# A change to a kernel

A Trainium2 kernel in raw Bass. Each change is traced through the code before it is run; then its result is given, and at the end why.

## The inputs

From the reference program:

~~~python
D_MODEL = 1024
BATCH = 1
SEQ = 512
DEPTH = 2
GRID_W = 64
CTX_LEN = 256
POOL_W = 256
POOL_WINDOWS = (2, 4, 8, 16)
POOL_GROUP = POOL_W // len(POOL_WINDOWS)
CONV_W = 256
CONV_K = 31
DIFF_W = 256
DIFF_HEADS = 4
DIFF_DH = DIFF_W // (2 * DIFF_HEADS)
NA_W = 256
NA_HEADS = 4
NA_DH = NA_W // NA_HEADS
NA_ROWS = 8
NA_COLS = 16
D_MIX = POOL_W + CONV_W + DIFF_W + NA_W
D_FF = 2816
N_MOD = 9
ROPE_BASE = 10000.0
EPS = 1e-6
LN_EPS = 1e-5
Q_BLOCK = 128
NEG_INF = -1e30
OFF_POOL = 0
OFF_CONV = OFF_POOL + POOL_W
OFF_DIFF = OFF_CONV + 2 * CONV_W
OFF_NA = OFF_DIFF + 3 * DIFF_W
D_IN = OFF_NA + 3 * NA_W
kernel_name = "hybrid_parallel_mixer_dit_block"
_drawn_inputs = setup_inputs
def setup_inputs(seed: int = 0) -> dict:
    key = jax.random.key(seed)
    ks = jax.random.split(key, 23)
    nrm = lambda k, shape, s: jax.random.normal(k, shape, jnp.float32) * s
    L, D = DEPTH, D_MODEL
    return {
        'x': nrm(ks[0], (BATCH, SEQ, D), 1.0),
        'c': nrm(ks[1], (BATCH, D), 1.0),
        'ctx': nrm(ks[2], (BATCH, CTX_LEN, D), 1.0),
        'c_ctx': nrm(ks[3], (D,), 1.0),
        'w_mod': nrm(ks[4], (L, D, N_MOD * D), 0.5 * D ** -0.5),
        'b_mod': nrm(ks[5], (L, N_MOD * D), 0.02),
        'g_norm': 1.0 + nrm(ks[6], (L, 3, D), 0.1),
        'ffn_in': nrm(ks[7], (L, 2, D, 2 * D_FF), D ** -0.5),
        'ffn_out': nrm(ks[8], (L, 2, D_FF, D), D_FF ** -0.5),
        'w_in': nrm(ks[9], (L, D, D_IN), D ** -0.5),
        'w_out': nrm(ks[10], (L, D_MIX, D), D_MIX ** -0.5),
        'pool_w': nrm(ks[11], (L, len(POOL_WINDOWS), POOL_GROUP, POOL_GROUP), POOL_GROUP ** -0.5),
        'pool_scale': 1.0 + nrm(ks[12], (L, POOL_W), 0.1),
        'conv_dw': nrm(ks[13], (L, CONV_K, CONV_W), CONV_K ** -0.5),
        'conv_dw_b': nrm(ks[14], (L, CONV_W), 0.02),
        'conv_ln_g': 1.0 + nrm(ks[15], (L, CONV_W), 0.1),
        'conv_ln_b': nrm(ks[16], (L, CONV_W), 0.02),
        'conv_pw': nrm(ks[17], (L, CONV_W, CONV_W), CONV_W ** -0.5),
        'conv_pw_b': nrm(ks[18], (L, CONV_W), 0.02),
        'diff_lambda': nrm(ks[19], (L, 4, DIFF_DH), 0.1),
        'diff_subln_g': 1.0 + nrm(ks[20], (L, 2 * DIFF_DH), 0.1),
        'na_rpb': nrm(ks[21], (L, NA_HEADS, 2 * NA_ROWS - 1, 2 * NA_COLS - 1), 0.1),
        'g_final': 1.0 + nrm(ks[22], (D,), 0.1),
    }
def setup_inputs(seed=0):
    import zlib
    import numpy as np
    out = dict(_drawn_inputs(seed))
    spreads = {}
    factors = {'pool_scale': 2.944,
     'conv_dw_b': 8.0,
     'conv_ln_g': 3.703,
     'conv_ln_b': 23.158,
     'conv_pw_b': 8.0,
     'diff_lambda': 5.851,
     'diff_subln_g': 3.66,
     'na_rpb': 45.157}
    for name, (base, spread) in spreads.items():
        noise = np.random.default_rng([zlib.crc32(name.encode()), seed]).standard_normal(out[name].shape)
        drawn = base * np.exp(spread * noise) if base else spread * noise
        out[name] = jnp.asarray(drawn.astype(out[name].dtype))
    for name, factor in factors.items():
        out[name] = (out[name] * factor).astype(out[name].dtype)
    return out
~~~

## The kernel

This version passes the check below. Parts that the changes do not touch are left out, as marked.

~~~python
import math
import numpy as np
import concourse.bass as bass
from concourse import mybir
F32 = mybir.dt.float32
F32R = mybir.dt.float32r
ALU = mybir.AluOpType
ACT = mybir.ActivationFunctionType
AX_X = mybir.AxisListType.X
P = 128
D = 1024
LAYERS = 2
LAT = 512
CTX = 256
TOK = LAT + CTX
DC = D // P
# ... lines 17 to 19 left out
N_MOD = 9
# ... lines 21 to 30 left out
DH = 64
DIFF_DH = 32
# ... lines 33 to 59 left out
        self.name, self.layer, self.half, self.group = name, layer, half, group
        self.pairs, self.kc, self.tokens, self.first = pairs, kc, tokens, first
        self.next_kc = 0
        self.after_norm = name == "mix_in" or name == "up" and group == 0
def plan_phases():
    out, unit = [], 0
    def add(name, layer, half, group, pairs, kc, tokens):
# ... lines 67 to 72 left out
    for layer in range(LAYERS):
        last = layer == LAYERS - 1
        for half in range(2):
# ... lines 76 to 154 left out
class Tally:
    def __init__(self, engine, sems):
        self.engine, self.sems, self.n = engine, sems, {}
    def wait(self, name, more=1):
        self.n[name] = self.n.get(name, 0) + more
        self.engine.wait_ge(self.sems[name], self.n[name])
    def skip(self, name, more=1):
        self.n[name] = self.n.get(name, 0) + more
# ... lines 163 to 165 left out
def trunk(nc, xT, cond, w_mod, b_mod, gains, g_final, w_up, w_down, w_in, w_out, pool_w, conv_pw,
          conv_vec, conv_taps, lam_in, subln, rpb, consts, rope, pool_inv, masks, out):
    sems = {name: nc.alloc_semaphore(name) for name in SEMAPHORES}
    cursor = [((nc.sbuf_base + 31) // 32) * 32]
    def place(name, shape, dtype=F32, at=None):
        size = 4 * int(np.prod(shape[1:]))
        at = (at + 31) // 32 * 32 if at is not None else None
        if at is None:
            at = cursor[0]
            cursor[0] = at + (size + 31) // 32 * 32
        return nc.alloc_sbuf_tensor_at(name, shape, dtype, offset=at)
# ... lines 177 to 189 left out
    mod_vec = place("mod_vec", [P, 2, LAYERS * N_MOD * DC])
# ... lines 191 to 195 left out
    scale1 = place("scale1", [P, 2, DC])
    gates = place("gates", [P, 2, DC])
    eps_t = place("eps_t", [P, 2])
# ... lines 199 to 209 left out
    nmax = place("nmax", [P, 4])
    esum = place("esum", [P, 4])
# ... lines 212 to 217 stand in the diff
    sq = [place(f"sq{s}", [P, TOK]) for s in range(2)]
# ... lines 219 to 224 stand in the diff
    pool_sb = place("pool_sb", [P, WC, P], at=at_ssq + 4 * WC * W)
    at_y = cursor[0]
    y_hi = place("y_hi", [P, DC, TOK], F32R)
    y_lo = place("y_lo", [P, DC, TOK], F32R)
# ... lines 229 to 235 left out
    first_rows = [place(f"first_rows{i}", [P, 2 * MOD_COLS], at=at_y + c * 4 * TOK) for i, c in enumerate((DC - 1, 2 * DC - 1))]
# ... lines 237 to 261 left out
    ps = nc.alloc_psum_tensor("ps", [P, 8 * 512], F32)
# ... lines 263 to 265 left out
    roots = [turn[:, 0:LAT // 4], turn[:, LAT // 4:LAT // 2]]
    spread = [turn[:, LAT:2 * LAT], turn[:, LAT // 2:LAT]]
# ... lines 268 to 275 left out
    def halves(tokens):
        return ((0, LAT, 0), (LAT, TOK, 1)) if tokens == TOK else ((0, LAT // 2, 0), (LAT // 2, LAT, 0))
# ... lines 278 to 295 left out
    def mod_chunk(layer, i):
        return (layer * N_MOD + i) * DC
# ... lines 298 to 313 left out
    with nc.Block() as block:
        @block.sync
        def _(sp):
# ... lines 317 to 328 left out
            def stack_heads(layer):
                scored = scores_before(layer)
                per_head = diff_scores(layer) // HEADS
                for h in range(HEADS):
# ... lines 333 to 343 left out
                    for s in range(2):
                        c = h // 2
                        rows = slice(DIFF_DH * ((2 * h + s) % 4), DIFF_DH * ((2 * h + s) % 4) + DIFF_DH)
# ... lines 347 to 388 left out
        def _(pool):
# ... lines 390 to 412 left out
            def mixer(layer, mods_before):
                pool.wait_ge(sems["mod_step"], MOD_STEPS * (mods_before - MOD_FIRST))
                pool.dma_start(rope_t[:, :, :], rope).then_inc(sems["rope_tables"], 16)
                pool.wait_ge(sems["norm_sum"], 2 * (2 + 3 * layer))
# ... lines 417 to 422 left out
                pool.wait_ge(sems["y_lo"], y_count(layer, 1))
# ... lines 424 to 426 left out
                def step(instruction):
# ... lines 428 to 431 left out
                for c, inv in enumerate((act_buf, hid_buf)):
# ... lines 433 to 440 left out
                    if c == 0:
                        step(pool.tensor_tensor(pool_a[DH:P, 1:n - 1], pool_b[DH:P, 0:n - 2], pool_b[DH:P, 2:n], ALU.add))
                        halves = (pool_b, pool_a)
                    else:
# ... lines 445 to 447 left out
                        halves = (pool_b, pool_a)
                    for g, buf in enumerate(halves):
                        rows = slice(DH * g, DH * g + DH)
# ... lines 451 to 461 left out
                def mask_band(h, row):
# ... lines 463 to 465 left out
                    pool.tensor_tensor(bands[h][:, :, :], bands[h][:, :, :], m,
                                       (ALU.mult, ALU.add)[row]).then_inc(sems[("band_step", "band_ready")[row]], 1)
# ... lines 468 to 473 left out
                def qk_low(n_split, c):
                    pool.wait_ge(sems["qk_hi"], 4 * layer + n_split + 1)
                    w = TOK if c >= WC or layer < LAYERS - 1 else LAT
                    pool.tensor_tensor(qk_lo[:, c, 0:w], z[:, DIFF_Q + c, 0:w], qk_hi[c][:, 0:w].bitcast(F32),
                                       ALU.subtract).then_inc(sems["qk_lo"], 1)
                pool.wait_ge(sems["rope_done"], layer + 1)
                load_band(HEADS - 1)
                for k, (kind, h, tiles, ctx, last) in enumerate(attention_steps(layer < LAYERS - 1)):
# ... lines 482 to 494 left out
                    pool.tensor_tensor(e_sb[:, e, keys], e_sb[:, e, keys], factor, ALU.mult).then_inc(sems["half_scaled"], 1)
            def normalize(tokens):
                a, b, _ = halves(tokens)[1]
                norms[0] += 1
# ... lines 499 to 505 stand in the diff
            pool.wait_ge(sems[f"mod_first{MOD_FIRST - 1}"], 16)
            fetch_mod(MOD_FIRST, wait=False)
            fetched = MOD_FIRST + 1
            for n_phase, (p, (b0, n)) in enumerate(zip(PHASES, MOD_PLAN)):
# ... lines 510 to 524 left out
        def _(act):
            t = Tally(act, sems)
            def split_hi(p, i, s, ahead):
                kc = ahead
                if not kc:
# ... lines 530 to 532 left out
                act.activation(w_hi[s][:, 0:kc, :], raw[s][:, 0:kc, :], ACT.Copy).then_inc(sems["split_hi"], 1)
            def square(src, s, tokens, wait_buffer):
                if wait_buffer is not None:
                    act.wait_ge(sems["sum_squares"], wait_buffer)
                act.activation(sq[s][:, 0:tokens], src, ACT.Square).then_inc(sems["square"], 1)
            def root(tokens, half):
# ... lines 539 to 545 stand in the diff
                act.activation(rstd[:, a:b], spread[1][:, 0:b - a], ACT.Copy).then_inc(sems["rstd_copied"], 1)
# ... lines 547 to 567 stand in the diff
            def first_copy(j):
                t.wait("first_sum")
                if j >= 2:
                    act.wait_ge(sems["first_turn"], j - 1)
# ... lines 572 to 593 stand in the diff
            t.wait("const_rows", 3)
            t.wait("cond_silu")
            act.wait_ge(sems["first_pad"], 14)
            act.activation(cact_pad[:, :, 0:2], cact[:, :, :].rearrange("p t k -> p k t"), ACT.Copy).then_inc(sems["first_pad"], 1)
# ... lines 598 to 600 left out
            ssq_made[0] += DC - 1
            for s in range(2):
# ... lines 603 to 609 stand in the diff
            t.wait("inputs", 16 * 9)
            def up(p, mods):
                n = p.tokens
                h0 = hidden[0]
                pair0 = p.first // 2
                def body(i, ahead):
                    act.wait_ge(sems["unit_done"], 2 * i + (p.first + 1))
                    act.activation(like_unit(act_buf[:, 0:n], n, is_flat(p, i)), of_unit(0, n, is_flat(p, i)), ACT.Silu).then_inc(sems["slot_free0"], 1)
                    split_hi(p, i, 0, ahead)
                    split_hi(p, i, 1, ahead)
                    act.wait_ge(sems["slot_free1"], i + (pair0 + 1))
                    act.activation(h_hi[:, i, 0:n], hid_buf[:, 0:n], ACT.Copy).then_inc(sems["hidden_hi"], 1)
                act.wait_ge(sems["y_lo"], y_made[0])
                for a, b, _ in segments(p, mods):
# ... lines 624 to 629 left out
            def down(p, mods, squares):
                n = p.tokens
                pair0 = p.first // 2
                s0 = ssq_made[0]
                def body(i, ahead):
                    for s in range(2):
                        split_hi(p, i, s, ahead)
                        if squares:
                            act.wait_ge(sems[slot_free[s]], i + (pair0 + 1))
                            start = isinstance(i, int) and i == 0
                            square(x[:, 2 * i + s, 0:n], s, n, None if start else 2 * i + (s0 + s - 1))
                for a, b, _ in segments(p, mods):
# ... lines 642 to 645 left out
                    else:
                        with loop(act, a, b) as i:
                            body(i, p.kc)
            def down_last(p, norm):
                i, s0 = p.pairs - 1, ssq_made[0]
                (a0, b0, _), (a1, b1, _) = halves(p.tokens)
                for s in range(2):
                    t.wait("updated")
                    act.wait_ge(sems["sum_squares"], s0 + 2 * i + s - 1)
                    act.activation(sq[s][:, a0:b0], x[:, 2 * i + s, a0:b0], ACT.Square).then_inc(sems["square"], 1)
                root(p.tokens, 0)
                def second_square(s):
                    act.wait_ge(sems[slot_free[s]], p.first // 2 + i + 1)
                    act.activation(sq[s][:, a1:b1], x[:, 2 * i + s, a1:b1], ACT.Square).then_inc(sems["square"], 1)
                split_hi(p, i, 0, p.next_kc)
# ... lines 661 to 667 stand in the diff
                    if m < 2:
                        second_square(m)
# ... lines 670 to 678 stand in the diff
            def mix_in(p):
                def body(i, tokens, func, ahead):
# ... lines 681 to 685 left out
                for a, b, tokens in z_segments(p.layer):
                    func = ACT.Sigmoid if a == CONV_G // 2 else ACT.Copy
                    if b - a == 1:
                        body(a, tokens, func, p.kc if b < p.pairs else p.next_kc)
                    else:
                        with loop(act, a, b) as i:
                            body(i, tokens, func, p.kc)
            def mixer(layer):
# ... lines 694 to 697 left out
                def copy_values(k):
                    act.wait_ge(sems["v_turned"], layer * (TOK // P) + k + 1)
                    act.activation(v_sb[:, k, :], turn[:, 0:512], ACT.Copy).then_inc(sems["v_ready0"], 1)
                def qk_hi_part(c):
                    w = TOK if c >= WC else n
                    act.activation(qk_hi[c][:, 0:w], z[:, DIFF_Q + c, 0:w], ACT.Copy).then_inc(sems["qk_hi"], 1)
                def conv_squares():
                    act.wait_ge(sems["pool_d"], WC * (layer + 1))
                    for c in range(WC):
                        t.wait("conv_cent")
                        act.activation((act_buf, hid_buf)[c][:, 0:n], sq[c][:, 0:n], ACT.Square).then_inc(sems["conv_sq"], 1)
                def conv_root_and_pool():
                    t.wait("conv_var")
                    act.activation(rquad[:, 0:n // 4], outs[:, 0:n // 4], ACT.Sqrt, bias=eps_t[:, 1:2], scale=1.0 / W).then_inc(sems["conv_sqrt"], 1)
                    for c in range(WC):
                        t.wait("pool_mm")
                        act.activation(z[:, POOL_U + c, 0:n], (turn, outs)[c][:, 0:n], ACT.Identity,
                                       scale=cvecs[:, layer, 4, c:c + 1]).then_inc(sems["pool_out"], 1)
                def conv_silu():
                    for c in range(WC):
                        t.wait("conv_norm")
                        act.activation(sq[c][:, 0:n], sq[c][:, 0:n], ACT.Silu, bias=cvecs[:, layer, 2, c:c + 1],
                                       scale=cvecs[:, layer, 1, c:c + 1]).then_inc(sems["conv_act"], 1)
                def conv_bias(c):
                    t.wait("conv_pw")
                    act.activation(z[:, 2 * c, 0:n], outs[:, 0:n], ACT.Identity,
                                   bias=cvecs[:, layer, 3, c:c + 1]).then_inc(sems["conv_out"], 1)
# ... lines 725 to 739 left out
                def exponentials(k, s):
                    kind, h, tiles, ctx, _ = steps[k]
# ... lines 742 to 816 left out
                    act.activation(y_hi[:, m, 0:n], mixed[m][:, 0:n], ACT.Copy).then_inc(sems["y_hi"], 1)
# ... lines 818 to 832 left out
        def _(dve):
            t = Tally(dve, sems)
            y_made, ssq_made, squares_made, hidden = [0], [0], [0], [0]
            def split_lo(p, i, s, ahead):
                kc = ahead
# ... lines 838 to 840 left out
                dve.tensor_tensor(w_lo[s][:, 0:kc, :], raw[s][:, 0:kc, :], w_hi[s][:, 0:kc, :].bitcast(F32),
                                  ALU.subtract).then_inc(sems["split_lo"], 1)
# ... lines 843 to 858 left out
            def mod_quarters(b):
                dve.wait_ge(sems["mod_turned"], b - (MOD_FIRST - 1))
                dve.tensor_reduce(mod_quads[:, :], mod_turn[:, :, :].rearrange("p t (n q) -> p (t n) q", q=QUAD), AX_X,
                                  ALU.add).then_inc(sems["mod_quads"], 1)
            def mod_finish(b):
                dve.wait_ge(sems["mod_sum"], b - (MOD_FIRST - 1))
                dve.tensor_tensor(mod_diag[:, :, :], mod_ps.rearrange("p (n a) -> p n a", a=P // QUAD),
                                  quad_of[:, :].rearrange("p (n a) -> p n a", n=1).to_broadcast([P, 4, P // QUAD]),
                                  ALU.mult).then_inc(sems["mod_diagonal"], 1)
                dve.wait_ge(sems["mod_diagonal"], 2 * b - (2 * MOD_FIRST - 1))
                dve.tensor_reduce(mod_out[:, :], mod_diag[:, :, :], AX_X, ALU.add).then_inc(sems["mod_diagonal"], 1)
                dve.wait_ge(sems["mod_diagonal"], 2 * b - (2 * MOD_FIRST - 2))
                dve.tensor_tensor(mod_vec[:, :, bass.ds(2 * b, 2)], mod_out[:, :].rearrange("p (t c) -> p t c", t=2),
                                  mod_bias[:, :, bass.ds(2 * b, 2)].to_broadcast([P, 2, 2]),
                                  ALU.add).then_inc(sems["mod_vec"], 1)
            def add_squares(m_first, s, tokens, made):
                if m_first:
                    dve.tensor_copy(ssq[:, 0:tokens], sq[s][:, 0:tokens]).then_inc(sems["sum_squares"], 1)
                else:
                    dve.wait_ge(sems["sum_squares"], made)
                    dve.tensor_tensor(ssq[:, 0:tokens], ssq[:, 0:tokens], sq[s][:, 0:tokens], ALU.add).then_inc(sems["sum_squares"], 1)
            def invert_root(tokens, half):
# ... lines 881 to 887 stand in the diff
                mods_ready(layer, 3 * norm + 1)
                a = mod_chunk(layer, 3 * norm + 1)
                for tok in range(2):
# ... lines 891 to 917 stand in the diff
            def up(p, b0, mods):
                n = p.tokens
                pair0 = p.first // 2
                h0 = hidden[0]
                def body(i, ahead, with_mod):
# ... lines 923 to 928 left out
                    dve.wait_ge(sems["slot_free0"], i + (pair0 + 1))
                    if h0 or not isinstance(i, int) or i:
                        dve.wait_ge(sems["hidden_lo"], i + h0)
                    else:
                        dve.wait_ge(sems["y_lo"], y_made[0])
                    flat = is_flat(p, i)
                    dve.tensor_tensor(like_unit(hid_buf[:, 0:n], n, flat), like_unit(act_buf[:, 0:n], n, flat), of_unit(1, n, flat),
                                      ALU.mult).then_inc(sems["slot_free1"], 1)
                    split_lo(p, i, 1, ahead)
                    dve.wait_ge(sems["hidden_hi"], i + (h0 + 1))
                    dve.tensor_tensor(h_lo[:, i, 0:n], hid_buf[:, 0:n], h_hi[:, i, 0:n].bitcast(F32), ALU.subtract).then_inc(sems["hidden_lo"], 1)
# ... lines 940 to 948 left out
            def down(p, b0, mods, squares, gate):
# ... lines 950 to 953 left out
                if p.group == 0:
                    dve.tensor_scalar(gates[:, :, :], mod_vec[:, :, a:a + DC], 1.0 if p.name == "mix_out" else 0.5, None,
                                      ALU.mult).then_inc(sems["gates_ready"], 1)
# ... lines 957 to 971 left out
                            dve.wait_ge(sems["square"], 2 * i + (q0 + s + 1))
# ... lines 973 to 983 left out
            def final_half(half):
                a, b, _ = halves(LAT)[half]
# ... lines 986 to 989 left out
            def down_last(p, b0, mods, norm):
# ... lines 991 to 1002 left out
                def add_square(half):
                    lo, hi, _ = parts[half]
                    dve.wait_ge(sems["square"], q0 + 2 * i + 1 + 2 * half)
                    dve.wait_ge(sems["sum_squares"], s0 + 2 * i + half)
                    dve.tensor_tensor(ssq[:, lo:hi], ssq[:, lo:hi], sq[0][:, lo:hi], ALU.add).then_inc(sems["sum_squares"], 1)
# ... lines 1008 to 1021 left out
                if norm is None:
# ... lines 1023 to 1027 left out
                def after(m):
                    if m == 0:
                        second_update(0)
                        split_lo(p, i, 0, p.next_kc)
                    if m == 1:
                        second_update(1)
                    if m == 2:
# ... lines 1035 to 1043 stand in the diff
                taps = [0]
                with_ctx = layer < LAYERS - 1
                conv_out = CONV_OUT if with_ctx else LAT
                def convolve(n):
                    for _ in range(n):
# ... lines 1049 to 1053 left out
                        if k == 0:
                            ins = dve.tensor_scalar(conv_acc[c][:, 0:conv_out], src, w, cvecs[:, layer, 0, c:c + 1], ALU.mult, ALU.add)
# ... lines 1056 to 1060 left out
                def rope(chunk, table):
                    half = DIFF_DH // 4
                    part = z[:, chunk, 0:LAT]
                    dve.stream_shuffle(sq[0][:, 0:LAT], part, [d ^ half for d in range(DIFF_DH)]).then_inc(sems["rope_step"], 1)
                    dve.tensor_tensor(sq[1][:, 0:LAT], part, rope_t[:, table, :], ALU.mult).then_inc(sems["rope_step"], 1)
                    t.wait("rope_step", 2)
                    dve.tensor_tensor(sq[0][:, 0:LAT], sq[0][:, 0:LAT], rope_t[:, table + 1, :], ALU.mult).then_inc(sems["rope_step"], 1)
                    t.wait("rope_step")
                    dve.tensor_tensor(part, sq[1][:, 0:LAT], sq[0][:, 0:LAT], ALU.add).then_inc(sems["rope_step"], 1)
# ... lines 1070 to 1074 left out
                for u in range(Z_UNITS):
                    split_lo(p, u // 2, u % 2, p.kc if u < Z_UNITS - 2 else p.next_kc)
                    if u == 3:
                        copied(2)
                        copied(3)
                        for c in range(WC):
                            for kind, (a, b) in kinds(TOK if with_ctx else LAT):
                                at = a + HALO * (kind + 1)
                                dve.tensor_tensor(conv_u[:, c, at:at + b - a], z[:, CONV_A + c, a:b],
                                                  z[:, CONV_G + c, a:b], ALU.mult).then_inc(sems["conv_u"], 1)
# ... lines 1085 to 1113 left out
            def mixer(layer):
# ... lines 1115 to 1142 left out
                spread = value_jobs(with_ctx)[-2][-1]
                def maxima(k, s):
                    kind, h, tiles, ctx, _ = steps[k]
# ... lines 1146 to 1164 left out
                def scale_probs(k):
                    kind, h, tiles, ctx, _ = steps[k]
# ... lines 1167 to 1208 left out
                for m in MIX_ORDER:
# ... lines 1210 to 1213 left out
                    t.wait("y_hi")
                    dve.tensor_tensor(y_lo[:, m, 0:n], mixed[m][:, 0:n], y_hi[:, m, 0:n].bitcast(F32), ALU.subtract).then_inc(sems["y_lo"], 1)
                y_made[0] += DC
            t.wait("cond_silu")
            def first_split(s):
                dve.wait_ge(sems["split_hi"], s + 1)
                dve.tensor_tensor(w_lo[s][:, 0:DC, :], raw[s][:, 0:DC, :], w_hi[s][:, 0:DC, :].bitcast(F32), ALU.subtract).then_inc(sems["split_lo"], 1)
            def first_mods(j):
                t.wait("first_turn")
                part = slice(2 * j, 2 * j + 2)
                for tok in range(2):
                    dve.tensor_tensor(mod_vec[:, tok, 0:2 * DC].rearrange("p (w m) -> p w m", w=2)[:, :, part], first_out[j][:, :, :, tok],
                                      mod_bias[:, 0, 0:2 * DC].rearrange("p (w m) -> p w m", w=2)[:, :, part],
                                      ALU.add).then_inc(sems["mod_vec"], 1)
                dve.wait_ge(sems["mod_vec"], 2 * j + 2)
                for tok in range(2):
                    ins = dve.scalar_tensor_tensor(scale1[:, tok, part], mod_vec[:, tok, DC + 2 * j:DC + 2 * j + 2], 1.0,
                                                   gain[:, 0, part], ALU.add, ALU.mult)
                ins.then_inc(sems["first_scale"], 1)
            def first_y():
                (a0, b0, _), (a1, b1, _) = halves(TOK)
                for m in range(DC + 1):
# ... lines 1236 to 1259 stand in the diff
                dve.wait_ge(sems["square"], m + 1)
                add_squares(m == 0, m % 2, TOK, m)
# ... lines 1262 to 1269 left out
            dve.tensor_reduce(quad_of[:, :], blocks, AX_X, ALU.add).then_inc(sems["quadsum"], 1)
            dve.tensor_reduce(mod_turn[:, 0, 0:QUAD], ident[:, :].rearrange("p (a q) -> p q a", q=QUAD), AX_X,
                              ALU.add).then_inc(sems["quadsum"], 1)
# ... lines 1273 to 1290 left out
        def _(pe):
            t = Tally(pe, sems)
            y_made, hidden, ssq_made, squares_made = [0], [0], [0], [0]
# ... lines 1294 to 1304 left out
            def norm_reduce(tokens, half):
                a, b, _ = halves(tokens)[half]
                q = (b - a) // 4
                for src, last in ((ssq, False), (sq[1], True)):
                    pe.wait_ge(sems["square" if last else "sum_squares"], (squares_made if last else ssq_made)[0])
                    for g in range(4):
                        mm = pe.matmul(roots[half][32 * g:32 * g + 32, 0:q], ones[:, 0:32], src[:, a + q * g:a + q * g + q],
                                       start=not last, stop=last)
                mm.then_inc(sems["norm_sum"], 1)
            def norm_spread(tokens, half):
                a, b, _ = halves(tokens)[half]
                q = (b - a) // 4
# ... lines 1317 to 1323 stand in the diff
                    pe.wait_ge(sems[f"mod_first{b}"], 16)
                if j:
                    pe.wait_ge(sems["first_rows"], j)
                else:
                    pe.wait_ge(sems["first_pad"], 15)
                for k in range(DC):
                    g = k % 4
# ... lines 1331 to 1336 stand in the diff
                        at = MOD_COLS * w + P * c
                        mm = pe.matmul(first_out[j][:, w, c, :], first_rows[j % 2][:, at:at + P], kind_of[:, :], start=True, stop=True)
                mm.then_inc(sems["first_turn"], 1)
            def run_last(p, b0, with_mod, rhs_hi, rhs_lo):
                i = p.pairs - 1
                (a0, c0, _), (a1, c1, _) = halves(p.tokens)
                for s in range(2):
                    pe.wait_ge(sems["split_lo"], 2 * i + p.first + s + 1)
                    pe.wait_ge(sems[slot_free[s]], p.first // 2 + i)
                    for k in range(p.kc):
                        mm = product(s, k, p.kc, rhs_hi, rhs_lo, [(a0, c0, 0)])
# ... lines 1348 to 1350 left out
                for s in range(2):
                    for k in range(p.kc):
                        if s == 0 and k == p.kc // 3:
# ... lines 1354 to 1360 stand in the diff
                ssq_made[0] += 1
                squares_made[0] += 2
            def run(p, b0, mods, rhs_hi, rhs_lo, ready, made):
                pair0 = p.first // 2
                def body(i, first, with_mod, tokens):
                    def unit_ready(s):
                        pe.wait_ge(sems["split_lo"], 2 * i + (p.first + s + 1))
                        if pair0 or not first:
                            pe.wait_ge(sems[slot_free[s]], i + pair0)
                    if first and p is PHASES[0]:
                        for k in range(p.kc):
                            pe.wait_ge(sems[ready], made + 2 * k + 2)
                            for s in range(2):
                                if k == 0:
                                    unit_ready(s)
# ... lines 1376 to 1383 stand in the diff
                        for half, (a, b, _) in enumerate(parts):
# ... lines 1385 to 1391 stand in the diff
                                        if k == 0 and half == 0:
                                            unit_ready(s)
                                        if s == 0:
                                            pe.wait_ge(sems[ready], made + half * DC + k + 1)
                                        mm = product(s, k, p.kc, rhs_hi, rhs_lo, [(a, b, a)])
                                        if k == p.kc - 1 and half == len(parts) - 1:
                                            mm.then_inc(sems["unit_done"], 1)
                        pe.wait_ge(sems[ready], made + 2 * DC)
                    elif first and p.name == "mix_out":
                        t.wait("head_sq")
                        for s, lo, hi in ((0, 0, 2), (None, 0, 0), (0, 2, 4), (1, 0, 4), (0, 4, 7), (1, 4, 7), (0, 7, 8), (1, 7, 8)):
                            if s is None:
                                for a, b in spans(tokens):
                                    mm = pe.matmul(turn[:, a:b], pairsum[:, :], act_buf[:, a:b], start=True, stop=True)
# ... lines 1406 to 1438 left out
            def mixer(layer):
# ... lines 1440 to 1474 left out
                def conv_spread():
# ... lines 1476 to 1478 left out
                    for g in range(4):
                        row, rows = (pick[:, g - 1, :], P) if g else (ones[0:1, :], 1)
# ... lines 1481 to 1495 left out
                def scores(k, s):
                    kind, h, tiles, ctx, _ = steps[k]
# ... lines 1498 to 1505 left out
                    else:
                        rows = slice(DH * (h % 2), DH * (h % 2) + DH)
# ... lines 1508 to 1542 left out
                def head_values(h, part, i, n_iter):
                    rows = slice(DH * (h % 2), DH * (h % 2) + DH)
# ... lines 1545 to 1558 left out
                def transpose_probs(k, s):
                    kind, h, tiles, ctx, _ = steps[k]
# ... lines 1561 to 1606 left out
                t.skip("head_out")
                t.skip("exp", 2)
                pe.wait_ge(sems["exp"], t.n["exp"])
            t.wait("cond_silu")
            t.wait("const_rows", 3)
            ssq_made[0] += DC - 1
# ... lines 1613 to 1622 stand in the diff
                    if p.name != "up" or p.group == 0:
                        made = y_made[0] - (DC if p.name == "mix_out" else 2 * DC)
                    run(p, b0 - p.after_norm, mods, y_hi, y_lo, "y_lo", made)
                    if p.name == "mix_in":
                        mixer(p.layer)
                        y_made[0] += DC
                    if p.name == "mix_out":
                        y_made[0] += 2 * DC
# ... lines 1631 to 1641 left out
def _weight_units(w, groups=1):
    rows, cols = w.shape
    return w.reshape(groups, rows // groups // P, P, cols // P, P).transpose(0, 3, 2, 1, 4)
def _constants():
# ... lines 1646 to 1656 left out
    scale = np.float32(DIFF_DH ** -0.5)
# ... lines 1658 to 1670 left out
def _layout(x, c, ctx, c_ctx, w_mod, b_mod, g_norm, ffn_in, ffn_out, w_in, w_out, pool_w, pool_scale,
            conv_dw, conv_dw_b, conv_ln_g, conv_ln_b, conv_pw, conv_pw_b, diff_lambda, diff_subln_g,
            na_rpb, g_final):
    tokens = np.concatenate([x[0], ctx[0]], 0)
# ... lines 1675 to 1678 left out
    bias = _feature_major(b_mod.reshape(-1))
# ... lines 1680 to 1711 left out
~~~

## The check

Each version is built for the chip and then run in the instruction-level simulator with its race detector on. The run must end, and the outputs must be finite and agree with the reference within bounds. A version can fail by a data race, a semaphore race, a deadlock, NaN or inf, wrong values, a read of memory that it has not written, or a refusal by the build. The simulator fills memory that was never written with NaN and refuses most reads of bytes that still belong to an earlier tile.

## Change 1, to the kernel above

~~~diff
--- before.py
+++ after.py
@@ -212,6 +212,7 @@
     rsum = place("rsum", [P, 4])
     nrsum = place("nrsum", [P, 4])
     pick = place("pick", [P, 3, P])
+    warm = place("warm", [P, 1])
     act_buf = place("act_buf", [P, TOK])
     hid_buf = place("hid_buf", [P, TOK])
     at_sq = cursor[0]
@@ -219,6 +220,7 @@
     at_rstd = cursor[0]
     rstd = place("rstd", [P, POOL_LEN])
     rquad = rstd[:, 0:TOK // 4]
+    rquads = [rstd[:, 0:LAT // 4], rstd[:, LAT // 4:LAT // 2]]
     at_ssq = cursor[0]
     ssq = place("ssq", [P, TOK])
     pw_sb = place("pw_sb", [P, WC, W], at=at_ssq)
@@ -499,7 +501,7 @@
                 pool.wait_ge(sems["rstd_copied"], norms[0])
                 for m in range(DC):
                     if m >= 2:
-                        pool.wait_ge(sems["affine"], 2 * DC * (norms[0] - 1) + DC + m - 1 if norms[0] > 1 else 2 * m - 2)
+                        pool.wait_ge(sems["affine"], DC * (norms[0] - 1) + m - 1)
                     pool.tensor_tensor(sq[m % 2][:, a:b], x[:, m, a:b], rstd[:, a:b], ALU.mult).then_inc(sems["normed1"], 1)
             norms = [0]
             normalize(TOK)
@@ -539,7 +541,7 @@
                 a, b, _ = halves(tokens)[half]
                 q = (b - a) // 4
                 t.wait("norm_sum")
-                act.activation(rquad[:, 0:q], roots[half][:, 0:q], ACT.Sqrt, bias=eps_t[:, 0:1], scale=1.0 / D).then_inc(sems["norm_sqrt"], 1)
+                act.activation(rquads[half][:, 0:q], roots[half][:, 0:q], ACT.Sqrt, bias=eps_t[:, 0:1], scale=1.0 / D).then_inc(sems["norm_sqrt"], 1)
             def copy_spread(tokens):
                 a, b, _ = halves(tokens)[1]
                 t.wait("spread1")
@@ -547,21 +549,28 @@
             def make_y(layer, norm, tokens, after=None):
                 t.wait("scale_ready")
                 shift = mod_chunk(layer, 3 * norm)
-                for half, (a, b, k) in enumerate(halves(tokens)):
-                    for m in range(DC):
-                        buf = (act_buf, hid_buf)[m % 2]
-                        t.wait(f"normed{half}")
-                        if m >= 2:
-                            act.wait_ge(sems["y_lo"], y_made[0] + half * DC + m - 1)
-                        act.activation(buf[:, a:b], sq[m % 2][:, a:b], ACT.Identity,
-                                       bias=mod_vec[:, k, shift + m:shift + m + 1],
-                                       scale=scale1[:, k, m:m + 1]).then_inc(sems["affine"], 1)
-                        t.wait("affine")
-                        if half == 0:
-                            act.activation(y_hi[:, m, a:b], buf[:, a:b], ACT.Copy).then_inc(sems["y_hi"], 1)
-                            if after:
-                                after(m)
+                a, b, k = halves(tokens)[0]
+                for m in range(DC):
+                    t.wait("normed0")
+                    act.activation(y_hi[:, m, a:b], sq[m % 2][:, a:b], ACT.Identity,
+                                   bias=mod_vec[:, k, shift + m:shift + m + 1]).then_inc(sems["y_hi"], 1)
+                    if after:
+                        after(m)
+                a, b, k = halves(tokens)[1]
+                for m in range(DC):
+                    buf = (act_buf, hid_buf)[m % 2]
+                    t.wait("normed1")
+                    if m >= 2:
+                        act.wait_ge(sems["y_lo"], y_made[0] + DC + m - 1)
+                    act.activation(buf[:, a:b], sq[m % 2][:, a:b], ACT.Identity, bias=mod_vec[:, k, shift + m:shift + m + 1],
+                                   scale=scale1[:, k, m:m + 1]).then_inc(sems["affine"], 1)
+                    t.wait("affine")
+                    act.activation(y_hi[:, m, a:b], buf[:, a:b], ACT.Copy).then_inc(sems["y_hi"], 1)
+                if norm != 1:
+                    load_silu()
                 y_made[0] += 2 * DC
+            def load_silu():
+                act.activation(warm[:, :], eps_t[:, 0:1], ACT.Silu)
             y_made = [0]
             ssq_made = [0]
             hidden = [0]
@@ -572,22 +581,23 @@
                 act.activation(first_rows[j % 2][:, :], first_ps, ACT.Copy).then_inc(sems["first_rows"], 1)
             def first_y():
                 (a0, b0, _), (a1, b1, _) = halves(TOK)
+                first_copy(0)
                 for m in range(DC):
                     buf = (act_buf, hid_buf)[m % 2]
                     if m % 2 == 0:
-                        first_copy(m // 2)
                         t.wait("first_scale")
                     t.wait("normed0")
+                    act.activation(y_hi[:, m, a0:b0], sq[m % 2][:, a0:b0], ACT.Identity, bias=mod_vec[:, 0, m:m + 1]).then_inc(sems["y_hi"], 1)
+                    if m % 2 == 0 and m < DC - 2:
+                        first_copy(m // 2 + 1)
+                    t.wait("normed1")
                     if m >= 2:
                         act.wait_ge(sems["y_lo"], 2 * m - 2)
-                    act.activation(buf[:, a0:b0], sq[m % 2][:, a0:b0], ACT.Identity, bias=mod_vec[:, 0, m:m + 1],
-                                   scale=scale1[:, 0, m:m + 1]).then_inc(sems["affine"], 1)
-                    t.wait("affine")
-                    act.activation(y_hi[:, m, a0:b0], buf[:, a0:b0], ACT.Copy).then_inc(sems["y_hi"], 1)
-                    t.wait("normed1")
                     act.activation(buf[:, a1:b1], sq[m % 2][:, a1:b1], ACT.Identity, bias=mod_vec[:, 1, m:m + 1],
                                    scale=scale1[:, 1, m:m + 1]).then_inc(sems["affine"], 1)
-                    t.skip("affine")
+                    t.wait("affine")
+                    act.activation(y_hi[:, m, a1:b1], buf[:, a1:b1], ACT.Copy).then_inc(sems["first_hi"], 1)
+                load_silu()
                 y_made[0] += 2 * DC
             t.wait("cond", 16)
             act.activation(cact[:, :, :], cvec[:, :, :], ACT.Silu).then_inc(sems["cond_silu"], 1)
@@ -603,7 +613,6 @@
                 act.wait_ge(sems[raw_loaded[s]], 16)
                 act.activation(w_hi[s][:, 0:DC, :], raw[s][:, 0:DC, :], ACT.Copy).then_inc(sems["split_hi"], 1)
             root(TOK, 0)
-            t.wait("spread0")
             root(TOK, 1)
             copy_spread(TOK)
             first_y()
@@ -661,7 +670,6 @@
                 if norm is None:
                     second_square(0)
                     second_square(1)
-                    t.wait("spread0")
                     root(p.tokens, 1)
                     return
                 def after(m):
@@ -670,9 +678,8 @@
                     if m == 2:
                         split_hi(p, i, 1, p.next_kc)
                     if m == 3:
-                        t.wait("spread0")
                         root(p.tokens, 1)
-                    if m == 6:
+                    if m == 5:
                         copy_spread(p.tokens)
                 make_y(*norm, p.tokens, after)
                 ssq_made[0] += DC
@@ -881,7 +888,7 @@
                 a, b, _ = halves(tokens)[half]
                 q = (b - a) // 4
                 t.wait("norm_sqrt")
-                dve.reciprocal(rquad[:, 0:q], rquad[:, 0:q]).then_inc(sems["rstd"], 1)
+                dve.reciprocal(rquads[half][:, 0:q], rquads[half][:, 0:q]).then_inc(sems["rstd"], 1)
             def mods_ready(layer, i):
                 dve.wait_ge(sems["mod_vec"], (mod_chunk(layer, i) + DC) // 2)
             def make_scale(layer, norm):
@@ -891,27 +898,24 @@
                     ins = dve.scalar_tensor_tensor(scale1[:, tok, :], mod_vec[:, tok, a:a + DC], 1.0,
                                                    gain[:, 3 * layer + norm, :], ALU.add, ALU.mult)
                 ins.then_inc(sems["scale_ready"], 1)
-            def make_y(tokens, after=None):
-                (a0, b0, _), (a1, b1, _) = halves(tokens)
+            def make_y(layer, norm, tokens, after=None):
+                (a0, b0, k0), (a1, b1, k1) = halves(tokens)
+                shift = mod_chunk(layer, 3 * norm)
+                t.wait("scale_ready")
                 t.wait("spread0")
                 for m in range(DC + 1):
                     if m < DC:
-                        if m >= 2:
-                            t.wait("affine")
-                        dve.tensor_tensor(sq[m % 2][:, a0:b0], x[:, m, a0:b0], spread[0][:, 0:b0 - a0], ALU.mult).then_inc(sems["normed0"], 1)
+                        dve.scalar_tensor_tensor(sq[m % 2][:, a0:b0], x[:, m, a0:b0], scale1[:, k0, m:m + 1], spread[0][:, 0:b0 - a0],
+                                                 ALU.mult, ALU.mult).then_inc(sems["normed0"], 1)
                     if m:
                         t.wait("y_hi")
-                        buf = (act_buf, hid_buf)[(m - 1) % 2]
-                        dve.tensor_tensor(y_lo[:, m - 1, a0:b0], buf[:, a0:b0], y_hi[:, m - 1, a0:b0].bitcast(F32),
-                                          ALU.subtract).then_inc(sems["y_lo"], 1)
+                        dve.scalar_tensor_tensor(y_lo[:, m - 1, a0:b0], sq[(m - 1) % 2][:, a0:b0], mod_vec[:, k0, shift + m - 1:shift + m],
+                                                 y_hi[:, m - 1, a0:b0].bitcast(F32), ALU.add, ALU.subtract).then_inc(sems["y_lo"], 1)
                     if after:
                         after(m)
-                t.skip("affine", 2)
                 for m in range(DC):
-                    t.wait("affine")
+                    t.wait("y_hi")
                     buf = (act_buf, hid_buf)[m % 2]
-                    dve.tensor_copy(y_hi[:, m, a1:b1], buf[:, a1:b1]).then_inc(sems["y_hi"], 1)
-                    t.wait("y_hi")
                     dve.tensor_tensor(y_lo[:, m, a1:b1], buf[:, a1:b1], y_hi[:, m, a1:b1].bitcast(F32),
                                       ALU.subtract).then_inc(sems["y_lo"], 1)
                 y_made[0] += 2 * DC
@@ -1035,9 +1039,9 @@
                         add_square(1)
                     if m == 3:
                         split_lo(p, i, 1, p.next_kc)
-                    if m == 5:
+                    if m == 4:
                         invert_root(p.tokens, 1)
-                make_y(p.tokens, after)
+                make_y(*norm, p.tokens, after)
             def mix_in(p):
                 layer = p.layer
                 t.n["zeros"] = layer
@@ -1236,24 +1240,22 @@
                     if m < DC:
                         if m % 2 == 0:
                             first_mods(m // 2)
-                        if m >= 2:
-                            dve.wait_ge(sems["affine"], 2 * m - 3)
                         if m == 0:
                             t.wait("spread0")
-                        dve.tensor_tensor(sq[m % 2][:, a0:b0], x[:, m, a0:b0], spread[0][:, 0:b0 - a0], ALU.mult).then_inc(sems["normed0"], 1)
+                        if m % 2 == 0:
+                            dve.wait_ge(sems["first_scale"], m // 2 + 1)
+                        dve.scalar_tensor_tensor(sq[m % 2][:, a0:b0], x[:, m, a0:b0], scale1[:, 0, m:m + 1], spread[0][:, 0:b0 - a0],
+                                                 ALU.mult, ALU.mult).then_inc(sems["normed0"], 1)
                     if m == 0:
                         first_split(1)
                     if m:
                         t.wait("y_hi")
+                        dve.scalar_tensor_tensor(y_lo[:, m - 1, a0:b0], sq[(m - 1) % 2][:, a0:b0], mod_vec[:, 0, m - 1:m],
+                                                 y_hi[:, m - 1, a0:b0].bitcast(F32), ALU.add, ALU.subtract).then_inc(sems["y_lo"], 1)
+                        t.wait("first_hi")
                         buf = (act_buf, hid_buf)[(m - 1) % 2]
-                        dve.tensor_tensor(y_lo[:, m - 1, a0:b0], buf[:, a0:b0], y_hi[:, m - 1, a0:b0].bitcast(F32),
-                                          ALU.subtract).then_inc(sems["y_lo"], 1)
-                        dve.wait_ge(sems["affine"], 2 * m)
-                        dve.tensor_copy(y_hi[:, m - 1, a1:b1], buf[:, a1:b1]).then_inc(sems["first_hi"], 1)
-                        t.wait("first_hi")
                         dve.tensor_tensor(y_lo[:, m - 1, a1:b1], buf[:, a1:b1], y_hi[:, m - 1, a1:b1].bitcast(F32),
                                           ALU.subtract).then_inc(sems["y_lo"], 1)
-                t.skip("affine", 2 * DC)
                 y_made[0] += 2 * DC
             t.wait("first_in", 32)
             for m in range(DC - 1):
@@ -1317,7 +1319,7 @@
                 t.wait("rstd")
                 for g in range(4):
                     row, rows = (pick[:, g - 1, :], P) if g else (ones[0:1, :], 1)
-                    mm = pe.matmul(spread[half][:, q * g:q * g + q], row, rquad[0:rows, 0:q], start=True, stop=True)
+                    mm = pe.matmul(spread[half][:, q * g:q * g + q], row, rquads[half][0:rows, 0:q], start=True, stop=True)
                 mm.then_inc(sems[f"spread{half}"], 1)
             def first_mods(j):
                 for b in (j, MOD_FIRST // 2 + j):
@@ -1331,6 +1333,7 @@
                     mm = pe.matmul(first_ps[QUAD * g:QUAD * g + QUAD, :], cact_pad[:, k, :], mod_start[:, j::MOD_FIRST // 2, k, :],
                                    start=(k < 4), stop=(k >= 4))
                 mm.then_inc(sems["first_sum"], 1)
+            def first_turn(j):
                 pe.wait_ge(sems["first_rows"], j + 1)
                 for w in range(2):
                     for c in range(MOD_COLS // P):
@@ -1354,7 +1357,7 @@
                             ssq_made[0] += DC - 1
                             squares_made[0] += DC
                             norm_reduce(p.tokens, 0)
-                        if s == 1 and k == 0:
+                        if s == 0 and k == p.kc // 3 + 5:
                             norm_spread(p.tokens, 0)
                         mm = product(s, k, p.kc, rhs_hi, rhs_lo, [(a1, c1, LAT)])
                     mm.then_inc(sems["unit_done"], 1)
@@ -1376,8 +1379,10 @@
                                 mm = product(s, k, p.kc, rhs_hi, rhs_lo, even_spans(tokens))
                                 if k == p.kc - 1:
                                     mm.then_inc(sems["unit_done"], 1)
-                            if k % 2 == 0 and k < DC - 2:
-                                first_mods(1 + k // 2)
+                            if k in (1, 3):
+                                first_mods(2 + k // 2)
+                            if k in (2, 4):
+                                first_turn(1 + k // 2)
                         t.wait("inputs", 16 * 9)
                     elif first and p.after_norm:
                         parts = [h for h in halves(p.tokens) if h[1] <= tokens]
@@ -1385,7 +1390,7 @@
                             for step in range(LAG[half] + p.kc):
                                 if half == 0 and step == 3 and pair0:
                                     norm_reduce(p.tokens, 1)
-                                if half == 0 and step == 6 and pair0:
+                                if half == 0 and step == 5 and pair0:
                                     norm_spread(p.tokens, 1)
                                 for s, k in ((0, step), (1, step - LAG[half])):
                                     if 0 <= k < p.kc:
@@ -1613,10 +1618,13 @@
             squares_made[0] += DC
             pe.wait_ge(sems["pick"], 4)
             norm_reduce(TOK, 0)
+            norm_reduce(TOK, 1)
+            first_mods(0)
             norm_spread(TOK, 0)
-            norm_reduce(TOK, 1)
             norm_spread(TOK, 1)
-            first_mods(0)
+            first_turn(0)
+            first_mods(1)
+            first_turn(1)
             y_made[0] += 2 * DC
             for p, (b0, mods) in zip(PHASES, MOD_PLAN):
                 if p.name in ("up", "mix_in", "mix_out"):
~~~

### Trace

1. The diff, in order.
   - `warm` [P,1] is added; `rquads` are rstd columns 0:128 and 128:256.
   - Pool `normalize` waits `affine` at DC per norm instead of 2*DC.
   - ACT `root` and DVE `invert_root` use `rquads[half]`.
   - ACT `make_y`: half 0 writes y_hi straight from sq plus bias; half 1 makes buf and y_hi. `load_silu` is added.
   - ACT `first_y`: `first_copy` runs one block ahead; `first_hi` now comes from ACT.
   - ACT startup and `down_last` lose `t.wait("spread0")`; `copy_spread` moves to m == 5.
   - DVE `make_y` and `first_y` multiply by scale1 and form y_lo from sq and mod_vec; `invert_root(1)` moves to m == 4.
   - PE: `first_mods` is split from `first_turn`, `norm_spread(0)` and `norm_spread(1)` come earlier, and the startup order changes.

2. Small operands. `warm` costs 32 bytes per partition and only ACT writes it; it reads eps_t, which `root` has already read by then. The new `scalar_tensor_tensor` has SBUF x, a [P,1] fp32 pointer and one PSUM tensor, spread[0]. The Trainium skill's page on PSUM permits one PSUM tensor input, so this is legal. The y_lo form reads sq, mod_vec and y_hi, all in SBUF.

3. Does the `affine` count agree? ACT makes 8 per norm. For norm 1, m=2, Pool waits 1, so chunk 0 has been read from sq[0]. For m=7 it waits 6, so chunk 5 has been read from sq[1]. For norm 2, m=2, it waits 8+1=9. ACT's own `t.wait("affine")` takes one per trip and the old skips are gone. The counts agree.

4. Is sq[m%2] in half 0 overwritten too early now that the affine wait is gone? At m=2, DVE writes sq[0]. In trip 1 it waited `y_hi` for chunk 0, so ACT has read it. DVE's own y_lo(0) read is the preceding operation on the same in-order engine, and the Vector page says a next op starts only after the pipe empties. For m=7 the y_hi wait of trip 6 covers chunk 5. The read-after-write of sq in y_lo is ordered by normed0, then ACT, then y_hi. Closed.

5. Are scale1 and mod_vec ready? In `first_y`, DVE waits `first_scale` at 1,2,3,4 for m=0,2,4,6, each after its `first_mods`. In `make_y`, DVE waits `scale_ready`, incremented by the last instruction of `make_scale`. `mods_ready` for chunk 3*norm+1 also covers the shift at 3*norm. Where `down_last` calls it is in omitted lines; the printed `after` holds no such call.

6. Half 1: ACT waits y_lo at y_made+8+m-1, so at m=2 that is y_made+9: half 0 finished and chunk 0 of half 1 subtracted, and act_buf is free. All y_hi increments come from ACT, 16 per norm; DVE waits 8+8. In `first_y`, y_hi gets 8 and first_hi gets 8. PE's y_lo wait of 2k+2 still means both halves of chunk k. Counts close.

7. Could the startup pipeline deadlock? PE runs `first_mods(0)`, the spreads, `first_turn(0)`, which needs first_rows 1 from ACT's `first_copy(0)`, then `first_mods(1)`. `first_turn(1)` needs first_rows 2; ACT does that copy after y_hi(0), which needs only `first_turn(0)`. PE k=1 waits y_lo 4, then runs `first_mods(2)`. ACT at m=2 does `first_copy(2)`, so y_lo 6 is reachable. k=2 runs `first_turn(2)`; DVE m=4 needs it before y_lo(3), and PE waits for that only at k=3. k=3 runs `first_mods(3)`, and k=4 needs chunk 4 after `first_copy(3)`. k=4 runs `first_turn(3)`, used at DVE m=6. No cycle.

8. Steady state. With kc=8, `norm_spread(0)` falls at k=2+5=7, the last trip; with kc=11, at 8. The mix_out y_hi first-half columns were read before it; the second half of `run_last` reads a1:c1, which is disjoint. ACT `root(1)` after m=3 needs PE's `norm_reduce(1)` at step 3, which needs only y_lo(2). `norm_spread(1)` at step 5 needs `invert_root(1)` after m=4, and `copy_spread` after m=5 waits for it. PE issues `norm_reduce(1)` only after `norm_spread(0)` has waited `rstd`, so ACT has finished reading roots[0].

9. rquads[1] occupies 128:256, and `copy_spread` writes 512:768 or 256:512. Neither overlaps. Removing the spread0 wait is safe in SBUF, since root(1) no longer overwrites the row that spread 0 reads.

10. Does startup keep the PSUM order of step 8? The new PE order is `norm_reduce(TOK, 0)`, `norm_reduce(TOK, 1)`, `first_mods(0)`, `norm_spread(TOK, 0)`. The first ends in `mm.then_inc(sems["norm_sum"], 1)`. ACT `root(TOK, 0)` then waits norm_sum and reads `roots[0][:, 0:q]`, q=128: turn columns 0:128, all partitions. PE's second reduce writes `roots[1][32 * g:32 * g + 32, 0:q]`, q=64: turn columns 128:192, all four quadrants.

11. Are the two in one bank? `copy_values` reads turn[:, 0:512], and PE matmuls write `turn[:, a:b]` over `spans`. The definition of turn is omitted, but roots at 0:256 and spread[1] at 256:512 beside spread[0] at 512:1024 fit a bank-aligned turn. roots[0] and roots[1] are then in one 2 KiB bank and the same quadrants.

12. Does anything hold back the second reduce? Its waits are `sum_squares` at ssq_made and `square` at squares_made, the same values the first reduce already met. There is no wait on norm_sqrt or rstd. Before the change, `norm_spread(TOK, 0)` stood between them with `t.wait("rstd")`, which followed ACT's read. So ACT's Sqrt read and eight PE writes are unordered. The PSUM page says a TensorE write against a ScalarE read in one bank and quadrant collides even at disjoint columns, and asks for guarding by bank. This one stays open.

13. A similar place: `first_mods(1)` writes first_ps with only `first_rows` >= 1 while DVE may read first_out[0]. Their banks are in omitted lines, so nothing is concluded.

14. Weighing: counts, buffers and the pipeline close. What remains is PE's startup `norm_reduce(TOK, 1)` beside ACT's read of roots[0], in one bank with no order between them, met before any output. The bytes are disjoint, so the failure depends on bank-level judgement; a PSUM bank conflict is the likeliest result.

Verdict before the run: it fails with a data race (chance of passing: 36 in 100).

### Result

The version failed with a data race.

~~~text
PsumBankConflict: PSUM bank conflict (core 0): Activation READ(ps) and the earlier PE WRITE(ps) both use PSUM bank 4, partitions 0-31, and nothing orders them: the earlier instruction is PE instruction #13 and engine Activation is only synchronized with PE instructions through #8.
Prior Instruction I-8429 :  PE Matmult wait:S[square]>=8 out=[dt.float32@ps_set+2176:[[4096, 32], [1, 64]]] in=[dt.float32@sq1_92_set+512:[[768, 128], [1, 64]], dt.float32@ones_r_73_set:[[128, 128], [1, 32]]] start_tensor_calc=False stop_tensor_calc=True tile_size=(128, 32) tile_position=(0, 0) 
Current Instruction I-1510 : ACT Activation wait:S[norm_sum]>=1 out=[dt.float32@rstd_93_set:[[792, 128], [1, 128]]] in=[dt.float32@ps_set+2048:[[4096, 128], [1, 128]], dt.float32@eps_t_72_set:[[2, 128], [1, 1]], 0.0009765625, 0] func=ActivationFunctionType.Sqrt  update:S[norm_sqrt]++1
~~~

## Trying a fix

Step 12 found it. PE #13 writes roots[1] at ps offset 2176 while Activation, synchronized only through #8, reads roots[0] at 2048: both in bank 4, partitions 0-31. The second reduce must follow norm_spread(TOK, 0), whose rstd wait orders it after that read.

~~~diff
--- before.py
+++ after.py
@@ -1619,7 +1619,7 @@
             pe.wait_ge(sems["pick"], 4)
             norm_reduce(TOK, 0)
-            norm_reduce(TOK, 1)
             first_mods(0)
             norm_spread(TOK, 0)
+            norm_reduce(TOK, 1)
             norm_spread(TOK, 1)
             first_turn(0)
~~~

The rstd wait in norm_spread(TOK, 0) follows ACT's Sqrt through norm_sqrt, so the second reduce can no longer meet that read. Every count stays, and root(TOK, 1) simply waits for the second norm_sum. The remaining risk is a fault hidden behind this one, such as first_mods(1) beside DVE's first_out[0] read; first_ps fills 512 columns, likely its own bank. Chance of passing: 77 in 100.

The patched version failed with a data race.

~~~text
RaceCondition: Single-core race (core 0)
WRITE(sq1_92) without proper synchronization with prior op READ(sq1_92) which is DVE instruction #25, but this WRITE is only synchronized with DVE instructions through #23.
Prior Instruction I-3932 : DVE TensorScalarPtr wait:S[y_hi]>=2 out=[dt.float32r@y_lo_98_set+768:[[6144, 128], [1, 512]]] in=[dt.float32@sq1_92_set:[[768, 128], [1, 512]], dt.float32@mod_vec_64_set+1:[[288, 128], [1, 1]], dt.float32@y_hi_97_set+768:[[6144, 128], [1, 512]]] op0=AluOpType.add reverse0=False op1=AluOpType.subtract reverse1=False apply_transpose=False is_tensor_scalar_addr=False is_scalar_tensor_tensor=True is_tensor_tensor_scan=False negate_second_output=False  update:S[y_lo]++1
[cut]
~~~

### A second try, on top of the first

The first fault is gone: no bank conflict shows, and one it hid does. DVE #25 waits y_hi>=2, so it is first_y's y_lo for chunk 1 in trip m=2, reading sq1 columns 0:512. The writer's line is cut; likely it is DVE's own sq[1] write at m=3, which follows without any wait on #25. Even m is covered because first_mods waits on later DVE mod_vec increments. Removing the affine waits exposed this, since sq is now read again by y_lo; queue order alone, trusted in step 4, does not order it. A repair must wait for y_lo of chunk m-2: 2*m-3 in first_y, where each chunk makes two. The same slip stands in make_y's half 0, with one per chunk: y_made[0] + m - 1.

~~~diff
--- before.py
+++ after.py
@@ -906,4 +906,6 @@
                 for m in range(DC + 1):
                     if m < DC:
+                        if m >= 2:
+                            dve.wait_ge(sems["y_lo"], y_made[0] + m - 1)
                         dve.scalar_tensor_tensor(sq[m % 2][:, a0:b0], x[:, m, a0:b0], scale1[:, k0, m:m + 1], spread[0][:, 0:b0 - a0],
                                                  ALU.mult, ALU.mult).then_inc(sems["normed0"], 1)
@@ -1245,4 +1247,6 @@
                         if m % 2 == 0:
                             dve.wait_ge(sems["first_scale"], m // 2 + 1)
+                        if m >= 2:
+                            dve.wait_ge(sems["y_lo"], 2 * m - 3)
                         dve.scalar_tensor_tensor(sq[m % 2][:, a0:b0], x[:, m, a0:b0], scale1[:, 0, m:m + 1], spread[0][:, 0:b0 - a0],
                                                  ALU.mult, ALU.mult).then_inc(sems["normed0"], 1)
~~~

Each write of sq now waits for the subtraction that last read that buffer, and that subtraction was issued one trip earlier on the same engine, so neither wait can deadlock. No increment changes, and the counts match those ACT already uses for y_lo. The remaining risk is another hidden fault in a later phase, where left-out lines decide the order around make_y and the moved spreads. Chance of passing: 77 in 100.

The patched version passed the check.

The run confirms both orders together; the added wait in `make_y` was tested by no run alone, and the patched version was not run on a chip. The patch cures the faults. It gives up the second reduce's overlap with the first Sqrt and reciprocal; at even m in `first_y` the wait is redundant. "the counts match": ACT waits `2 * m - 2` there, not 2*m-3. That first_ps has its own bank rests on left-out lines. "Removing the affine waits exposed this": those waits covered ACT's read only; the fault came with DVE's new read of sq in the subtraction. The writer's line stayed cut, so that it is the write at m == 3 is inferred from the printed code.

## Why change 1 failed

The first rule is bank-level. The Trainium skill's page on PSUM states it: guard by bank × quadrant, not by address. The original kernel had `norm_spread(TOK, 0)` between the reduces, and its `t.wait("rstd")` comes after ACT's Sqrt.

The second rule concerns reuse of a buffer on one engine. The check does not take DVE's queue order as proof that an earlier read has finished before a later write; a wait or an explicit drain must show it. Before the change ACT alone read the first half of sq there, and DVE's `affine` waits covered that read.

A chip would be harmed by the first fault too whenever the accesses overlap: the page measured the collision error for a TensorE write against a ScalarE read, disjoint columns included, with mostly wrong read data. This pair on a chip: not run. Whether a chip would meet the second fault is not shown.

The trace in hindsight. The verdict was right. Step 12 decided the first message; step 11 inferred the bank from left-out lines, and the message confirms it.
Step 4, "Closed": the second message shows that it was not. The `y_hi` wait covers ACT's read, not DVE's own. "a next op starts only after the pipe empties": the page adds that an op that is not held starts earlier. "the preceding operation" is also wrong: in `first_y` the second-half subtraction intervenes, and at even m `first_mods` too.
Step 7, "needs only `first_turn(0)`": `normed0`, and so `spread0`, too.
Step 8, "needs only y_lo(2)": `norm_reduce` also waits `sum_squares` and `square`. "the last trip": k=7 ends only the s == 0 pass; s == 1 follows.
Step 14, "buffers and the pipeline close": the reuse of sq did not.
Step 5 rests partly on left-out lines. On step 13, the patched version still runs `first_mods(1)` straight after `first_turn(0)`, and the check reported nothing there.

To carry over. When a reorder moves a matmul ahead of another step, check whether the wait inside that step also ordered an ACT or DVE access to the same PSUM bank and quadrant, even at disjoint columns. When an engine becomes a new reader of a buffer that it also rewrites, see that a wait on that read, or on a later compute instruction of the same engine, or an explicit drain, comes before the next write.
